# A change to a kernel

A Trainium2 kernel in raw Bass. Each change is traced through the code before it is run; then its result is given, and at the end why.

## The inputs

From the reference program:

~~~python
D_MODEL = 1024
BATCH = 1
SEQ = 2048
DEPTH = 1
HEAD_DIM = 64
MIX_WIDTH = D_MODEL
RWKV_WIDTH = MIX_WIDTH // 2
ATTN_WIDTH = MIX_WIDTH - RWKV_WIDTH
RWKV_HEADS = RWKV_WIDTH // HEAD_DIM
ATTN_Q_HEADS = ATTN_WIDTH // HEAD_DIM
ATTN_KV_HEADS = 2
ATTN_GROUP = ATTN_Q_HEADS // ATTN_KV_HEADS
DECAY_LORA = 64
ICLR_LORA = 64
GATE_LORA = 128
N_DIRS = 2
WINDOW = 128
BLOCK = 128
REL_BUCKETS = 32
REL_MAX_DIST = 128
D_FF = ((8 * D_MODEL // 3 + 127) // 128) * 128
CONV_WIDTH = 3
NORM_EPS = 1e-6
LNX_EPS = 64e-5
RWKV_SPLITS = [RWKV_WIDTH, 2 * RWKV_WIDTH, 3 * RWKV_WIDTH,
               3 * RWKV_WIDTH + DECAY_LORA, 3 * RWKV_WIDTH + DECAY_LORA + ICLR_LORA]
RWKV_COLS = 3 * RWKV_WIDTH + DECAY_LORA + ICLR_LORA + GATE_LORA
KV_COLS = ATTN_KV_HEADS * HEAD_DIM
ATTN_COLS = ATTN_WIDTH + 2 * KV_COLS
N_IN = RWKV_COLS + ATTN_COLS
kernel_name = "hybrid_rwkv7_swa_convglu_encoder"
_drawn_inputs = setup_inputs
def setup_inputs(seed: int = 0) -> dict:
    key = jax.random.key(seed)
    ks = jax.random.split(key, 26)
    L, C = DEPTH, RWKV_WIDTH
    nrm = lambda k, shape, s: jax.random.normal(k, shape, jnp.float32) * s
    return {
        "x": nrm(ks[0], (BATCH, SEQ, D_MODEL), 1.0),
        "g_mix": 1.0 + nrm(ks[1], (L, D_MODEL), 0.02),
        "w_in": nrm(ks[2], (L, D_MODEL, N_IN), D_MODEL ** -0.5),
        "mu_prev": jax.random.uniform(ks[3], (L, RWKV_COLS), jnp.float32, 0.0, 0.5),
        "mu_next": jax.random.uniform(ks[4], (L, RWKV_COLS), jnp.float32, 0.0, 0.5),
        "w0": jax.random.uniform(ks[5], (L, N_DIRS, C), jnp.float32, -6.5, -1.0),
        "w2": nrm(ks[6], (L, N_DIRS, DECAY_LORA, C), 0.1),
        "a0": nrm(ks[7], (L, N_DIRS, C), 0.3),
        "a2": nrm(ks[8], (L, N_DIRS, ICLR_LORA, C), 0.5 * ICLR_LORA ** -0.5),
        "g2": nrm(ks[9], (L, GATE_LORA, C), GATE_LORA ** -0.5),
        "k_k": 0.85 + nrm(ks[10], (L, C), 0.05),
        "k_a": 1.0 + nrm(ks[11], (L, C), 0.05),
        "r_k": nrm(ks[12], (L, RWKV_HEADS, HEAD_DIM), 0.1),
        "lnx_w": 1.0 + nrm(ks[13], (L, C), 0.02),
        "lnx_b": nrm(ks[14], (L, C), 0.01),
        "q_gain": 1.0 + nrm(ks[15], (L, HEAD_DIM), 0.02),
        "k_gain": 1.0 + nrm(ks[16], (L, HEAD_DIM), 0.02),
        "rel_bias": nrm(ks[17], (REL_BUCKETS, ATTN_Q_HEADS), 0.3),
        "sink": nrm(ks[18], (L, ATTN_Q_HEADS), 0.5),
        "w_out": nrm(ks[19], (L, MIX_WIDTH, D_MODEL), MIX_WIDTH ** -0.5),
        "g_ffn": 1.0 + nrm(ks[20], (L, D_MODEL), 0.02),
        "w_up": nrm(ks[21], (L, D_MODEL, 2 * D_FF), D_MODEL ** -0.5),
        "conv_w": nrm(ks[22], (L, CONV_WIDTH, 2 * D_FF), CONV_WIDTH ** -0.5),
        "conv_b": nrm(ks[23], (L, 2 * D_FF), 0.01),
        "w_down": nrm(ks[24], (L, D_FF, D_MODEL), D_FF ** -0.5),
    }
def setup_inputs(seed=0):
    import zlib
    import numpy as np
    out = dict(_drawn_inputs(seed))
    spreads = {}
    factors = {'g_mix': 3.504,
     'w2': 4.276,
     'lnx_w': 28.062,
     'lnx_b': 60.821,
     'q_gain': 8.0,
     'k_gain': 8.0,
     'rel_bias': 7.87,
     'sink': 8.0,
     'g_ffn': 12.647,
     'conv_b': 24.917}
    for name, (base, spread) in spreads.items():
        noise = np.random.default_rng([zlib.crc32(name.encode()), seed]).standard_normal(out[name].shape)
        drawn = base * np.exp(spread * noise) if base else spread * noise
        out[name] = __import__('jax').numpy.asarray(drawn.astype(out[name].dtype))
    for name, factor in factors.items():
        out[name] = (out[name] * factor).astype(out[name].dtype)
    return out
~~~

## The kernel

This version passes the check below. Parts that the changes do not touch are left out, as marked.

~~~python
from contextlib import ExitStack
import numpy as np
import concourse.bass as bass
from concourse import mybir
ALU = mybir.AluOpType
ACT = mybir.ActivationFunctionType
AX_X = mybir.AxisListType.X
F32 = mybir.dt.float32
F32R = mybir.dt.float32r
P = 128
T = 2048
DM = 1024
# ... lines 13 to 15 left out
HD = 64
# ... lines 17 to 20 left out
L = 64
NCH = T // L
# ... lines 23 to 32 left out
def columns_at(widths):
    at, out = 0, {}
    for name, n in widths.items():
        out[name] = (at, at + n)
        at += n
    return out, at
# ... lines 39 to 59 left out
def semaphores(nc, ctx, phase, names):
    return {n: ctx.enter_context(nc.semaphore(f"{phase}_{n}")) for n in names}
# ... lines 62 to 64 left out
def norm_programs(K, S, x, loaded, gain, sq, inv, scaled, p_ss, hi, lo):
    at = lambda t, k, n: t[:, k, n * NT:(n + 1) * NT]
    def act_program(act):
# ... lines 68 to 83 left out
        for n in range(TN):
            for k in range(KD):
# ... lines 86 to 91 left out
                K.nc.scalar.copy(at(hi, k, n), scaled[:, k % 2]).then_inc(S["high"], 1)
# ... lines 93 to 100 left out
    def dve_program(dve):
        def low(g):
            k, n = g % KD, g // KD
            dve.wait_ge(S["high"], g + 1)
            K.nc.vector.tensor_tensor(at(lo, k, n), scaled[:, k % 2], at(hi, k, n).bitcast(F32),
# ... lines 106 to 131 left out
        S = semaphores(nc, ctx, "start", ["const_in", "rb_in", "x_in0", "x_in1", "x_in2", "x_in3", "ones_set",
                                          "bias_row", "bias_copied", "bias_out"] + NORM_SEMAPHORES)
# ... lines 134 to 188 left out
def attn_project_block(nc, K):
    with ExitStack() as ctx:
        sb = lambda n, s, t=F32: ctx.enter_context(nc.sbuf_tensor("attn_project_" + n, s, t))
        ps = lambda n, s: ctx.enter_context(nc.psum_tensor("attn_project_" + n, s, F32))
        S = semaphores(nc, ctx, "attn_project", ["w_in", "w_hi", "w_lo", "projected", "squared", "copied",
                                                 "summed", "rooted", "inverted", "normed", "turned",
                                                 "v_copied"])
# ... lines 196 to 206 left out
        with nc.Block() as block:
# ... lines 208 to 214 left out
            def _(pe):
# ... lines 216 to 221 left out
                def turn_v(n):
# ... lines 223 to 225 left out
                    for t in range(NT // P):
                        mm = pe.transpose(p_v[:, n % 2, t], raw[:, n % 2, t * P:(t + 1) * P], K.const("ident"))
                    mm.then_inc(S["turned"], 1)
                for m in range(QK + 1):
                    for n in range(TN):
# ... lines 231 to 235 left out
                        toks = slice(n * NT, (n + 1) * NT)
                        for k in range(KD):
                            if n == 0:
                                pe.wait_ge(S["w_lo"], m * KD + k + 1)
                            mm = product(pe, p_proj[:, g % 2], w_hi[:, k], w_lo[:, k], K.h_hi[:, k, toks],
                                         K.h_lo[:, k, toks], k == 0, k == KD - 1)
                            if n == TN - 1 or k == KD - 1:
                                mm.then_inc(S["projected"], 1)
# ... lines 244 to 308 left out
def attention_block(nc, K):
    HH = AH // 2
    with ExitStack() as ctx:
        sb = lambda n, s: ctx.enter_context(nc.sbuf_tensor("attention_" + n, s, F32))
        ps = lambda n, s: ctx.enter_context(nc.psum_tensor("attention_" + n, s, F32))
        S = semaphores(nc, ctx, "attention", [
            "bias_in", "q_zeroed", "sink_neg", "scored", "biased", "max", "neg_max", "exped", "turned",
            "turned_copied", "weighed", "out_turned", "out_copied", "out_saved"]
            + [f"{n}{j}" for j in range(2) for n in ("q_staged", "sink_sub", "sink_exp", "den", "den_inv", "normed")])
# ... lines 318 to 345 left out
        with nc.Block() as block:
            @block.sync
            def _(sp):
                rows = K.bias_rows
                for h in range(AH):
                    src = bass.AP(rows.tensor, h * P * 512 + 127, [[511, P], [1, 3 * P]])
# ... lines 352 to 360 left out
            def _(pe):
# ... lines 362 to 369 left out
                def turn(b, h):
# ... lines 371 to 373 left out
                    for c in range(lo // P, hi // P):
                        mm = pe.transpose(p_t[:, h % 2, c * P:(c + 1) * P],
                                          s_sb[:, h % 4, c * P:(c + 1) * P], ident)
                    mm.then_inc(S["turned"], 1)
                def weigh(b, h):
# ... lines 379 to 383 left out
                    for c in range(lo // P, hi // P):
                        v = K.v_tok[:, bass.ds(b - 1 + c, 1), :].rearrange("p a d -> p (a d)")
                        mm = pe.matmul(p_o[:, j, h % HH, :], prob_t[:, h % 2, c, :], v,
                                       start=(c == lo // P), stop=(c == hi // P - 1))
                    mm.then_inc(S["weighed"], 1)
                def turn_out(b):
# ... lines 390 to 392 left out
                    for u in range(RU):
                        mm = pe.transpose(p_ot[:, u, :],
                                          o_sb[:, 2 * u:2 * u + 2, :].rearrange("p a d -> p (a d)"), ident)
                    mm.then_inc(S["out_turned"], 1)
# ... lines 397 to 408 left out
            def _(act):
                act.wait_ge(S["q_zeroed"], 1)
                def stage(b, j):
                    rows = slice(HD * j, HD * j + HD)
                    wait(act, "scored", b * AH - AH + HH * j + HH)
                    nc.scalar.activation(q_heads[rows, HH * j:HH * j + HH, :],
                                         K.qk[rows, 0:HH, bass.ds(b * P, P)], ACT.Copy,
# ... lines 416 to 422 left out
                def sink_exp(b, j):
                    half = slice(HH * j, HH * j + HH)
# ... lines 425 to 460 left out
            def _(dve):
# ... lines 462 to 465 left out
                def sink_sub(b, j):
                    half = slice(HH * j, HH * j + HH)
# ... lines 468 to 471 left out
                def norm(b, j):
                    half = slice(HH * j, HH * j + HH)
# ... lines 474 to 512 left out
def rwkv_project_block(nc, K):
    RKV = 3 * RU
    with ExitStack() as ctx:
        sb = lambda n, s, t=F32: ctx.enter_context(nc.sbuf_tensor("rwkv_project_" + n, s, t))
        S = semaphores(nc, ctx, "rwkv_project", ["padded", "keep_a", "keep_set", "w_in", "w_hi", "w_lo"]
                       + [f"{n}{b}" for b in range(2)
                          for n in ("projected", "copied", "mixed0", "mixed1", "mixed2", "stored")]
                       + ["lora_copied"])
# ... lines 521 to 526 left out
        p_proj = ctx.enter_context(nc.psum_tensor("p_rwkv", [P, 2, TN, NT], F32))
# ... lines 528 to 530 left out
        with nc.Block() as block:
# ... lines 532 to 558 left out
            def _(pe):
                def tile(g, b, first, last):
                    pe.wait_ge(S["w_lo"], g * 2 + b + 1)
                    for n in range(TN):
                        if not first:
                            pe.wait_ge(S[f"copied{b}"], (g - 1) * TN + n + 1)
                        toks = slice(n * NT, (n + 1) * NT)
                        for k in range(KD):
                            mm = product(pe, p_proj[:, b, n], w_hi[:, b, k], w_lo[:, b, k],
                                         K.h_hi[:, k, toks], K.h_lo[:, k, toks], k == 0, k == KD - 1)
                        mm.then_inc(S[f"projected{b}"], 1)
# ... lines 570 to 630 left out
def gates_block(nc, K):
    CN = NT // L
    with ExitStack() as ctx:
# ... lines 634 to 637 left out
        S = semaphores(nc, ctx, "gates", by_pe + by_act
                       + ["kk", "kn", "w_in", "k_in0", "k_in1", "saved0", "saved1"])
# ... lines 640 to 654 left out
        with nc.Block() as block:
# ... lines 656 to 678 left out
            def _(pe):
                prime(pe, [S["lora"], S["ss"]])
                pe.wait_ge(S["w_in"], 16)
                def body(n, b, i):
                    for u in range(RU):
# ... lines 684 to 688 left out
                        if u == 0:
                            done(pe, "sq", n)
                            free(pe, "log", n)
                            for v in range(RU):
                                mm = pe.matmul(p_ss[:, v], K.const("heads_ones"), sq[:, v], start=True,
                                               stop=True)
                            mm.then_inc(S["ss"], 1)
                over(pe, body)
            @block.scalar
            def _(act):
                act.dma_start(lora[:, :, :], K.d["lora"]).then_inc(S["w_in"], 16)
                act.sem_inc(S["sig"], 4)
                prime(act, [S[n] for n in by_act if n != "sig"])
                def body(n, b, i):
                    done(act, "kk", n)
                    free(act, "ss", n)
                    nc.scalar.activation(sq[:, :, :], kk[:, b], ACT.Square).then_inc(S["sq"], 1)
                    act.wait_ge(S[f"saved{b}"], i * 48 + 16)
                    for u in range(RU):
                        for j in range(4):
                            act.wait_ge(S["lora"], n * 4 * RU + u * 4 + j + 2)
                            to = out[:, b, :, RU * (j + j // 2) + u, :]
                            nc.scalar.activation(to, by_chunk(p_lora[:, j]), ACT.Sigmoid,
                                                 bias=K.vec("a0" if j % 2 else "w0",
                                                            (j // 2) * RU + u)).then_inc(S["sig"], 1)
                    act.preload_act_table_set("natural_log_exp_and_others")
                    done(act, "ss", n)
                    act.wait_ge(S["kn"], n + 2)
                    nc.scalar.activation(inv[:, :, :], p_ss[:, :, :], ACT.Ln, bias=K.vec("tiny")).then_inc(
                        S["log"], 1)
                    done(act, "log", n)
                    nc.scalar.activation(inv[:, :, :], inv[:, :, :], ACT.Exp, scale=-0.5).then_inc(
                        S["inv"], 1)
                over(act, body)
            @block.gpsimd
            def _(pool):
                prime(pool, [S["kk"]])
                def body(n, b, i):
                    pool.wait_ge(S[f"k_in{b}"], i * 16 + 16)
                    free(pool, "kn", n)
                    free(pool, "sq", n)
                    for u in range(RU):
                        op = nc.gpsimd.tensor_tensor(
                            by_chunk(kk[:, b, u]), keys[:, b, :, u, :],
                            K.vec("k_k", u).unsqueeze(2).to_broadcast([P, CN, L]), ALU.mult)
                    op.then_inc(S["kk"], 1)
                over(pool, body)
            @block.vector
            def _(dve):
                dve.sem_inc(S["kn"], 2)
                def body(n, b, i):
                    dve.wait_ge(S[f"saved{b}"], i * 48 + 16)
                    done(dve, "kk", n)
                    done(dve, "inv", n)
                    for u in range(RU):
                        op = nc.vector.tensor_tensor(out[:, b, :, 2 * RU + u, :], by_chunk(kk[:, b, u]),
                                                     by_chunk(inv[:, u]), ALU.mult)
                    op.then_inc(S["kn"], 1)
                over(dve, body)
        end_phase(nc, S)
def recurrence_block(nc, K):
    NL = len(LEVELS)
    ND = NL - 1
    NDT = NL - 2
    LAST = NCH - 1
    with ExitStack() as ctx:
        def sb(n, *s):
            return [ctx.enter_context(nc.sbuf_tensor(f"rec_{n}{d}", [P, *s], F32)) for d in range(2)]
        def sems(*names):
            return {n: [ctx.enter_context(nc.semaphore(f"rec_{n}{d}")) for d in range(2)] for n in names}
        dma = sems("rkv_in")
        by_pe = sems("ab", "ak", "a", "vbd", "bt", "kt", "p", "dm", "dtm", "x", "z", "u", "h", "y")
        by_dve = sems("scan", "a_t", "r_t", "b_bd", "k_bd", "dec_live", "rb", "d0", "d1", "rk", "akb", "bb",
                      "dt0", "dt1", "dup", "dtup", "uc", "h1", "h2", "y_add")
        by_act = sems("dec", "grow", "v_bd", "a_bd", "r_bd", "asb", "vb", "kb", "pb", "xs", "zs")
# ... lines 764 to 770 stand in the diff
        dec = sb("dec", RU, L + 1)
        grow = sb("grow", RU, L)
        b1 = sb("b1", RU, L)
        kd = sb("kd", RU, L)
        ar = sb("ar", RU, 2 * L)
        a_bd = sb("a_bd", RU, P)
        b_bd = sb("b_bd", RU, P)
        k_bd = sb("k_bd", RU, P)
        v_bd = sb("v_bd", RU, P)
        r_bd = sb("r_bd", RU, P)
        dec_live = sb("dec_live", RU)
        a_low = sb("a_low", RU, P)
        rb_bd = sb("rb_bd", RU, P)
        rk_bd = sb("rk_bd", RU, P)
        ak_bd = sb("ak_bd", RU, P)
        D = sb("D", RU, P)
        DT = sb("DT", RU, P)
        ct = sb("ct", NL, RU, P)
        vtok_bd = sb("vtok_bd", RU, P)
        btok_bd = sb("btok_bd", RU, P)
        ktok_bd = sb("ktok_bd", RU, P)
        pb = sb("pb", RU, P)
        xs = sb("xs", RU, P)
        us = sb("us", RU, P)
        H = sb("H", RU, P)
        mask_at, mask_cols = columns_at(MASK_COLS)
        masks = ctx.enter_context(nc.sbuf_tensor("rec_masks", [P, mask_cols], F32))
        mask_of = lambda n: masks[:, mask_at[n][0]:mask_at[n][1]]
        one_less_ka = ctx.enter_context(nc.sbuf_tensor("rec_oka", [P, RU], F32))
        bank = [[ctx.enter_context(nc.psum_tensor(f"rec_bank{j}{d}", [P, RU, P], F32)) for j in range(4)]
                for d in range(2)]
        turn = lambda ap, d: ap[:, :, ::-1] if d else ap
        over_units = lambda m: m.unsqueeze(1).to_broadcast([P, RU, m.shape[-1]])
        over_time = lambda v: v.unsqueeze(2).to_broadcast([P, RU, L])
        twice = lambda x: x.unsqueeze(2).to_broadcast([P, RU, 2, L])
        blocks2 = lambda m: m.rearrange("p (a t) -> p a t", a=2).unsqueeze(1).to_broadcast([P, RU, 2, L])
        halves2 = lambda x: x.rearrange("p u (a t) -> p u a t", a=2)
        R_, K_, V_ = (slice(RU * j, RU * j + RU) for j in range(3))
        group = lambda d, name: slice(RU * (GATES.index(name) - 2 * d), RU * (GATES.index(name) - 2 * d) + RU)
        decay_of = lambda d: gat[d][:, group(d, f"decay{d}")]
        iclr_of = lambda d: gat[d][:, group(d, f"iclr{d}")]
        kk_of = lambda d: gat[d][:, group(d, "kk")]
        HALVES = [(slice(64 * h, 64 * h + 64), slice(64 * h, 64 * h + 64)) for h in range(2)]
        def tokens(c, d):
            if d == 0:
                return bass.ds(c * L, L)
            return bass.ds((NCH - 1 - c) * L if isinstance(c, int) else c * -L + (NCH - 1) * L, L)
        def done(eng, name, d, c, j=0, per=1):
            eng.wait_ge(S[name][d], c * per + j + 2)
        def free(eng, name, d, c, j=0, per=1):
            eng.wait_ge(S[name][d], c * per + j + 1)
        def start_transpose(eng, tt, d, c):
            done(eng, "asb", d, c)
            eng.wait_ge(S["dm"][d], c * ND + 1)
            tt(DT[d][:, :, :], a_low[d][:, :, :], over_units(mask_of("pair_low2")), ALU.mult).then_inc(
                S["dt0"][d], 1)
            done(eng, "dt0", d, c)
            tt(DT[d][:, :, :], DT[d][:, :, :], over_units(K.const("ident")), ALU.add).then_inc(
                S["dt1"][d], 1)
        def chunks(eng, prep0, main):
            prep0(0)
            with eng.Fori(0, LAST) as c:
                main(c, True)
            main(LAST, False)
        with nc.Block() as block:
            @block.sync
            def _(sp):
                rkv_dram = K.rkv.rearrange("c p m t -> p c (m t)")
                gat_dram = K.gates.rearrange("c p m t -> p c (m t)")
                def load(c):
                    for d in range(2):
                        for n in ("v_bd", "scan", "kd", "b1", "r_t", "a_t"):
                            free(sp, n, d, c)
                        at = c if d == 0 else (NCH - 1 - c if isinstance(c, int) else c * -1 + (NCH - 1))
                        sp.dma_start(rkv[d][:, :, :].rearrange("p m t -> p (m t)"),
                                     rkv_dram[:, bass.ds(at, 1), :]).then_inc(S["rkv_in"][d], 16)
                        sp.dma_start(gat[d][:, :, :].rearrange("p m t -> p (m t)"),
                                     gat_dram[:, bass.ds(at, 1), 2 * d * RU * L:(2 * d + 3) * RU * L]).then_inc(
                            S["rkv_in"][d], 16)
                sp.dma_start(masks[:, :], K.d["masks"]).then_inc(init, 16)
                load(0)
                with sp.Fori(0, LAST) as c:
                    load(c + 1)
            @block.tensor
            def _(pe):
                for n in by_pe:
# ... lines 857 to 865 stand in the diff
                        mm = pe.transpose(to[:, u], x[:, u], ident)
                    return mm
                def main(c, nxt):
                    for d in range(2):
                        B = bank[d]
                        done(pe, "a_bd", d, c)
                        done(pe, "b_bd", d, c)
                        free(pe, "xs", d, c)
                        each(B[3], a_bd[d], b_bd[d]).then_inc(S["a"][d], 1)
# ... lines 875 to 884 stand in the diff
                    for d in range(2):
                        done(pe, "rb", d, c)
                        done(pe, "d0", d, c)
                        turned(bank[d][1], b_bd[d]).then_inc(S["bt"][d], 1)
                        done(pe, "rk", d, c)
                        done(pe, "akb", d, c)
                        turned(bank[d][2], k_bd[d]).then_inc(S["kt"][d], 1)
                        done(pe, "ct", d, c, 0, NL)
                        done(pe, "d1", d, c)
                        done(pe, "vb", d, c)
                        each(bank[d][0], ct[d][:, 0], D[d]).then_inc(S["p"][d], 1)
                    for l in range(NL):
                        if l > 0:
                            for d in range(2):
                                done(pe, "ct", d, c, l, NL)
                                done(pe, "dup", d, c, l - 1, ND)
                                each(bank[d][0], ct[d][:, l], D[d]).then_inc(S["p"][d], 1)
                        if l == 1:
                            for d in range(2):
# ... lines 904 to 912 stand in the diff
                                done(pe, "xs", d, c)
                                done(pe, "dtup", d, c, NDT - 1, NDT)
                                each(bank[d][2], D[d], xs[d]).then_inc(S["z"][d], 1)
                            for d in range(2):
                                done(pe, "pb", d, c, l, NL)
                                done(pe, "zs", d, c)
                                each(bank[d][0], pb[d], xs[d]).then_inc(S["u"][d], 1)
                            break
                        for d in range(2):
                            done(pe, "pb", d, c, l, NL)
                            if l == 0:
                                done(pe, "dt1", d, c)
                                done(pe, "bb", d, c)
                            else:
                                done(pe, "dtup", d, c, l - 1, NDT)
                            each(bank[d][1], DT[d], pb[d]).then_inc(S["dm"][d], 1)
                        if l < NDT:
                            for d in range(2):
                                if l == 0:
                                    done(pe, "kb", d, c)
                                each(bank[d][2], pb[d], DT[d]).then_inc(S["dtm"][d], 1)
# ... lines 934 to 951 stand in the diff
                    prime(act, S[n])
                act.wait_ge(init, INIT)
                def spread(dst, src):
                    for rows, cols in HALVES:
                        op = nc.scalar.copy(dst[rows, :, cols], src[rows])
                    return op
                def prep_decays(c, d):
                    done(act, "scan", d, c)
                    for n in ("a_t", "r_t", "dec_live"):
                        free(act, n, d, c)
                    nc.scalar.activation(dec[d][:, :, 1:L + 1], csum[d][:, :, :], ACT.Exp,
                                         scale=-KAPPA).then_inc(S["dec"][d], 1)
                    for n in ("b_bd", "k_bd"):
                        free(act, n, d, c)
                    nc.scalar.activation(grow[d][:, :, :], csum[d][:, :, :], ACT.Exp,
                                         scale=KAPPA).then_inc(S["grow"][d], 1)
                def prep_values(c, d):
                    act.wait_ge(S["rkv_in"][d], c * 32 + 32)
                    free(act, "vbd", d, c)
                    spread(v_bd[d], turn(rkv[d][:, V_], d)).then_inc(S["v_bd"][d], 1)
                def prep_spread(c, d):
                    done(act, "a_t", d, c)
                    free(act, "x", d, c)
                    spread(a_bd[d], ar[d][:, :, 0:L]).then_inc(S["a_bd"][d], 1)
                    done(act, "r_t", d, c)
                    free(act, "y", d, c)
                    spread(r_bd[d], ar[d][:, :, L:2 * L]).then_inc(S["r_bd"][d], 1)
                def main(c, nxt):
                    for d in range(2):
                        done(act, "a", d, c)
                        free(act, "ct", d, c, 0, NL)
                        free(act, "dt0", d, c)
                        nc.scalar.copy(a_low[d][:, :, :], bank[d][3][:, :, :]).then_inc(S["asb"][d], 1)
                        done(act, "vbd", d, c)
                        free(act, "y", d, c)
                        nc.scalar.copy(vtok_bd[d][:, :, :], bank[d][0][:, :, :]).then_inc(S["vb"][d], 1)
                    for d in range(2):
                        done(act, "kt", d, c)
                        free(act, "h", d, c)
                        nc.scalar.copy(ktok_bd[d][:, :, :], bank[d][2][:, :, :]).then_inc(S["kb"][d], 1)
                    for l in range(NL):
                        for d in range(2):
                            done(act, "p", d, c, l, NL)
                            if l == 0:
                                free(act, "u", d, c)
                            else:
                                done(act, "dm", d, c, l - 1, ND)
                            if 1 <= l <= NDT:
                                done(act, "dtm", d, c, l - 1, NDT)
                            nc.scalar.copy(pb[d][:, :, :], bank[d][0][:, :, :]).then_inc(S["pb"][d], 1)
                        if l == 1:
                            for d in range(2):
                                done(act, "x", d, c)
                                free(act, "u", d, c)
                                free(act, "uc", d, c)
                                nc.scalar.copy(xs[d][:, :, :], bank[d][3][:, :, :]).then_inc(S["xs"][d], 1)
                        if nxt:
                            for d in range(2):
                                if l == 1:
                                    prep_decays(c + 1, d)
                                if l == 2:
                                    prep_values(c + 1, d)
                    for d in range(2):
                        done(act, "z", d, c)
                        nc.scalar.copy(xs[d][:, :, :], bank[d][2][:, :, :]).then_inc(S["zs"][d], 1)
                    for d in range(2):
                        if nxt:
                            prep_spread(c + 1, d)
                def prep0(c):
                    for f in (prep_decays, prep_values, prep_spread):
                        for d in range(2):
                            f(c, d)
                chunks(act, prep0, main)
            @block.gpsimd
            def _(pool):
                for n in by_pool:
                    prime(pool, S[n])
                nc.gpsimd.memset(K.y[:, :, :], 0.0).then_inc(init, 1)
                pool.wait_ge(init, INIT)
                tt = nc.gpsimd.tensor_tensor
                def prep_iclr(c, d):
                    pool.wait_ge(S["rkv_in"][d], c * 32 + 32)
                    free(pool, "b_bd", d, c)
                    icl = turn(iclr_of(d), d)
                    tt(b1[d][:, :, :], icl, turn(kk_of(d), d), ALU.mult).then_inc(S["b1"][d], 1)
                    free(pool, "k_bd", d, c)
                    tt(kd[d][:, :, :], icl, over_time(K.vec("k_a")), ALU.mult).then_inc(S["t1"][d], 1)
                    done(pool, "t1", d, c)
                    tt(kd[d][:, :, :], kd[d][:, :, :], over_time(one_less_ka[:, :]), ALU.add).then_inc(
                        S["t2"][d], 1)
                    done(pool, "t2", d, c)
                    tt(kd[d][:, :, :], kd[d][:, :, :], turn(rkv[d][:, K_], d), ALU.mult).then_inc(
                        S["kd"][d], 1)
                def main(c, nxt):
                    for l in range(NL):
                        mask = mask_of("level_masks")[:, l * P:(l + 1) * P]
                        for d in range(2):
                            if l == 0:
                                done(pool, "asb", d, c)
                                pool.wait_ge(S["p"][d], c * NL + 1)
                            tt(ct[d][:, l], a_low[d][:, :, :], over_units(mask), ALU.mult).then_inc(
                                S["ct"][d], 1)
                            if l == 0 and d == 0:
                                start_transpose(pool, tt, d, c)
                        if nxt and l == 2:
                            for d in range(2):
                                prep_iclr(c + 1, d)
                def prep0(c):
                    for d in range(2):
                        prep_iclr(c, d)
                chunks(pool, prep0, main)
            @block.vector
            def _(dve):
                for n in by_dve:
                    prime(dve, S[n])
                for d in range(2):
# ... lines 1068 to 1073 stand in the diff
                tt = nc.vector.tensor_tensor
                def prep_scan(c, d):
                    dve.wait_ge(S["rkv_in"][d], c * 32 + 32)
                    free(dve, "grow", d, c)
                    for u in range(RU):
                        x = decay_of(d)[:, u]
                        op = nc.vector.tensor_tensor_scan(csum[d][:, u], mask_of("ones_row"),
                                                          x[:, ::-1] if d else x, 0.0, ALU.mult, ALU.add)
                    op.then_inc(S["scan"][d], 1)
                def prep_scaled(c, d):
                    done(dve, "dec", d, c)
                    for n in ("ak", "a_bd", "r_bd"):
                        free(dve, n, d, c)
                    nc.vector.scalar_tensor_tensor(out=ar[d][:, :, 0:L], in0=turn(kk_of(d), d), scalar=-1.0,
                                                   in1=dec[d][:, :, 0:L], op0=ALU.mult,
                                                   op1=ALU.mult).then_inc(S["a_t"][d], 1)
                    tt(ar[d][:, :, L:2 * L], turn(rkv[d][:, R_], d), dec[d][:, :, 1:L + 1],
                       ALU.mult).then_inc(S["r_t"][d], 1)
                    for n in ("grow", "b1", "kd"):
                        done(dve, n, d, c)
                    free(dve, "bt", d, c)
                    for rows, cols in HALVES:
                        op = tt(b_bd[d][rows, :, cols], b1[d][rows], grow[d][rows], ALU.mult)
                    op.then_inc(S["b_bd"][d], 1)
                    free(dve, "kt", d, c)
                    for rows, cols in HALVES:
                        op = tt(k_bd[d][rows, :, cols], kd[d][rows], grow[d][rows], ALU.mult)
                    op.then_inc(S["k_bd"][d], 1)
                def main(c, nxt):
                    ident = over_units(K.const("ident"))
                    for d in range(2):
                        free(dve, "h2", d, c)
                        nc.vector.tensor_copy(dec_live[d][:, :], dec[d][:, :, L]).then_inc(
                            S["dec_live"][d], 1)
                    for d in range(2):
                        B1, B2 = bank[d][1], bank[d][2]
                        done(dve, "ab", d, c)
                        free(dve, "u", d, c)
                        tt(halves2(D[d]), twice(B1[:, :, 0:L]), blocks2(mask_of("pair_up2")),
                           ALU.mult).then_inc(S["d0"][d], 1)
                        done(dve, "d0", d, c)
                        tt(D[d][:, :, :], D[d][:, :, :], ident, ALU.add).then_inc(S["d1"][d], 1)
                        free(dve, "y", d, c)
                        tt(halves2(rb_bd[d]), twice(B1[:, :, L:]), blocks2(mask_of("incl2")),
                           ALU.mult).then_inc(S["rb"][d], 1)
                        done(dve, "ak", d, c)
                        tt(halves2(rk_bd[d]), twice(B2[:, :, L:]), blocks2(mask_of("incl2")),
                           ALU.mult).then_inc(S["rk"][d], 1)
                        free(dve, "x", d, c)
                        tt(halves2(ak_bd[d]), twice(B2[:, :, 0:L]), blocks2(mask_of("strict2")),
                           ALU.mult).then_inc(S["akb"][d], 1)
                        if d == 1:
                            start_transpose(dve, tt, d, c)
                    for d in range(2):
                        done(dve, "bt", d, c)
                        free(dve, "h", d, c)
                        nc.vector.tensor_copy(btok_bd[d][:, :, :], bank[d][1][:, :, :]).then_inc(
                            S["bb"][d], 1)
                    for l in range(ND):
                        for d in range(2):
                            done(dve, "dm", d, c, l, ND)
                            tt(D[d][:, :, :], bank[d][1][:, :, :], D[d][:, :, :], ALU.add).then_inc(
                                S["dup"][d], 1)
                        if l < NDT:
                            for d in range(2):
                                done(dve, "dtm", d, c, l, NDT)
                                tt(DT[d][:, :, :], bank[d][2][:, :, :], DT[d][:, :, :], ALU.add).then_inc(
                                    S["dtup"][d], 1)
# ... lines 1142 to 1147 left out
                    for d in range(2):
                        done(dve, "u", d, c)
                        free(dve, "y", d, c)
                        tt(us[d][:, :, :], bank[d][0][:, :, :], xs[d][:, :, :], ALU.add).then_inc(S["uc"][d], 1)
                    for d in range(2):
                        done(dve, "y", d, c)
                        to = K.y[:, :, tokens(c, d)]
                        done(dve, "h", d, c)
                        tt(H[d][:, :, :], bank[d][1][:, :, :], H[d][:, :, :], ALU.add).then_inc(
                            S["h1"][d], 1)
                        for rows, cols in HALVES:
                            op = tt(to[rows], turn(bank[d][2][rows, :, cols], d), to[rows], ALU.add)
# ... lines 1160 to 1162 left out
                        tt(H[d][:, :, :], H[d][:, :, :],
# ... lines 1164 to 1169 left out
                chunks(dve, prep0, main)
        end_phase(nc, {(n, d): s[d] for n, s in S.items() for d in range(2)} | {"i": init})
def finish_rwkv_block(nc, K):
    STEPS = TN * RU
    with ExitStack() as ctx:
        sb = lambda n, s: ctx.enter_context(nc.sbuf_tensor("finish_" + n, s, F32))
        ps = lambda n, s: ctx.enter_context(nc.psum_tensor("finish_" + n, s, F32))
        S = semaphores(nc, ctx, "finish", [
            "mean", "square_mean", "dot", "gate", "centred", "norm0", "key3", "bonus", "with_bonus", "done",
            "squared", "log", "inv", "norm1", "key1", "key0", "key2", "attn_in", "w_in", "rkv_in0",
            "rkv_in1", "rest"])
# ... lines 1181 to 1197 left out
        toks = lambda n: slice(n * NT, (n + 1) * NT)
        loaded = lambda eng, n: eng.wait_ge(S[f"rkv_in{n % 2}"], 48 * (n // 2 + 1))
        with nc.Block() as block:
            @block.sync
            def _(sp):
                for n in range(TN):
                    at = slice(n * (NT // L), (n + 1) * (NT // L))
                    for name in ("bonus", "key3", "key2", "key0"):
                        done(sp, name, (n - 1) * RU - 1)
                    sp.dma_start(rkv[:, n % 2].rearrange("p c m t -> p c (m t)"),
                                 K.rkv.rearrange("c p m t -> p c (m t)")[:, at, :]).then_inc(
                        S[f"rkv_in{n % 2}"], 16)
                    for d in range(2):
                        g = GATES.index(f"iclr{d}") * RU * L
                        sp.dma_start(icl[:, n % 2, d].rearrange("p c m t -> p c (m t)"),
                                     K.gates.rearrange("c p m t -> p c (m t)")[:, at, g:g + RU * L]).then_inc(
# ... lines 1214 to 1307 left out
def out_project_block(nc, K):
    MP = KD // 2
    with ExitStack() as ctx:
        sb = lambda n, s, t=F32: ctx.enter_context(nc.sbuf_tensor("out_" + n, s, t))
        S = semaphores(nc, ctx, "out", ["w_in0", "w_in1", "x_in", "w_hi", "w_lo", "mix_hi", "mix_lo",
                                        "summed", "added", "saved"])
# ... lines 1314 to 1319 left out
        p_o = ctx.enter_context(nc.psum_tensor("out_p", [P, 2, TN, NT], F32))
        mix = lambda k: K.y[:, k] if k < RU else K.attn[:, k - RU]
        steps = [(mp, k) for mp in range(MP) for k in range(KD)]
        with nc.Block() as block:
# ... lines 1324 to 1341 left out
            def _(pe):
                for g, (mp, k) in enumerate(steps):
# ... lines 1344 to 1346 left out
                    for i in range(2):
                        for n in range(TN):
                            if k == 0 and mp >= 1:
                                pe.wait_ge(S["added"], ((mp - 1) * 2 + i) * TN + n + 1)
                            toks = slice(n * NT, (n + 1) * NT)
# ... lines 1352 to 1364 left out
            def _(dve):
# ... lines 1366 to 1375 left out
                for g, (mp, k) in enumerate(steps):
                    if g + 1 < len(steps):
                        split(g + 1)
                    if k == KD - 1:
                        dve.wait_ge(S["x_in"], 16 * (mp + 1))
                        for i in range(2):
                            for n in range(TN):
                                dve.wait_ge(S["summed"], g * SUMS + i * TN + n + 1)
                                toks = slice(n * NT, (n + 1) * NT)
# ... lines 1385 to 1387 left out
def second_norm_block(nc, K):
    with ExitStack() as ctx:
        sb = lambda n, s: ctx.enter_context(nc.sbuf_tensor("norm2_" + n, s, F32))
        S = semaphores(nc, ctx, "norm2", NORM_SEMAPHORES)
        sq = sb("sq", [P, 2, NT])
        inv = sb("inv", [P, 2, NT])
        p_ss = ctx.enter_context(nc.psum_tensor("norm2_p", [P, 2, NT], F32))
# ... lines 1395 to 1407 left out
def up_block(nc, K):
    with ExitStack() as ctx:
# ... lines 1410 to 1413 left out
        S = semaphores(nc, ctx, "up", by_dve + by_act + by_pe + ["w_in", "w_hi", "w_lo", "padded", "saved"])
# ... lines 1415 to 1420 left out
        p_u = ctx.enter_context(nc.psum_tensor("up_p", [P, 2, TN, NT], F32))
# ... lines 1422 to 1428 left out
        with nc.Block() as block:
# ... lines 1430 to 1449 left out
            def _(pe):
                prime(pe, [S[n] for n in by_pe])
                def body(j, last):
                    for half, c in enumerate("gv"):
                        pe.wait_ge(S["w_lo"], j * 2 + half + 1)
                        for n in range(TN):
                            toks = slice(n * NT, (n + 1) * NT)
                            pe.wait_ge(S["copied_" + c], j * TN + n + 1)
                            for k in range(KD):
                                mm = product(pe, p_u[:, half, n], w_hi[:, half, k], w_lo[:, half, k],
                                             K.h_hi[:, k, toks], K.h_lo[:, k, toks], k == 0, k == KD - 1)
                            mm.then_inc(S["proj_" + c], 1)
# ... lines 1462 to 1523 left out
def down_block(nc, K):
    SLOTS = FT // 2
    with ExitStack() as ctx:
        sb = lambda n, s, t=F32: ctx.enter_context(nc.sbuf_tensor("down_" + n, s, t))
        S = semaphores(nc, ctx, "down", [f"w_in{k}" for k in range(FT)] + [f"act_in{k}" for k in range(SLOTS)]
                       + ["x_in", "w_hi", "w_lo", "act_hi", "act_lo", "summed", "added", "saved"])
# ... lines 1530 to 1532 left out
        at = sb("act", [P, SLOTS, NT])
# ... lines 1534 to 1545 left out
        with nc.Block() as block:
            @block.sync
            def _(sp):
                sp.sem_inc(S["saved"], 16)
                def load_act(first, k):
                    sp.dma_start(at[:, k % SLOTS], act_dram[:, k, bass.ds(first, NT)]).then_inc(
# ... lines 1552 to 1579 left out
            def _(pe):
                def body(n, last):
                    for k in range(FT):
# ... lines 1583 to 1585 left out
                        for m in range(KD):
                            if k == 0:
                                pe.wait_ge(S["added"], n * KD + m + 1)
                            cols = slice(m * P, (m + 1) * P)
                            product(pe, p_d[:, m], w_hi[:, b, cols], w_lo[:, b, cols], at_hi[:, b],
# ... lines 1591 to 1593 left out
            def _(act):
                act.sem_inc(S["summed"], 2 * KD)
                def split(n, k):
# ... lines 1597 to 1600 left out
                    nc.scalar.copy(at_hi[:, k % 2], at[:, k % SLOTS]).then_inc(S["act_hi"], 1)
# ... lines 1602 to 1609 left out
            def _(dve):
                dve.sem_inc(S["added"], KD)
                def split(n, k):
# ... lines 1613 to 1616 left out
                    nc.vector.tensor_tensor(at_lo[:, k % 2], at[:, k % SLOTS], at_hi[:, k % 2].bitcast(F32),
# ... lines 1618 to 1635 left out
def build(nc, d, out):
# ... lines 1637 to 1643 left out
    K.bias_rows = nc.dram_tensor("bias_rows", [AH, P, 512], F32, kind=d["_scratch"]).ap()
    K.rkv = nc.dram_tensor("rkv_chunks", [NCH, P, 3 * RU, L], F32, kind=d["_scratch"]).ap()
    K.gates = nc.dram_tensor("gate_chunks", [NCH, P, len(GATES) * RU, L], F32, kind=d["_scratch"]).ap()
# ... lines 1647 to 1657 left out
def phases(nc, K):
    hold = lambda n, s, t=F32, side="left": nc.sbuf_tensor(n, s, t, side=side)
    wide = [P, KD, T]
    right = ExitStack()
    with hold("h_hi", wide, F32R) as K.h_hi, hold("h_lo", wide, F32R) as K.h_lo:
# ... lines 1663 to 1670 left out
    with hold("y", [P, RU, T]) as K.y:
        recurrence_block(nc, K)
        with hold("attn", [P, RU, T]) as K.attn:
            finish_rwkv_block(nc, K)
            right.close()
            K.x2 = right.enter_context(hold("x2", wide, F32, "right"))
            out_project_block(nc, K)
    with hold("h2_hi", wide, F32R) as K.h_hi, hold("h2_lo", wide, F32R) as K.h_lo:
# ... lines 1679 to 1682 left out
def kernel(**inputs):
# ... lines 1684 to 1691 left out
    def tiles(w, cols):
        w = w[:, cols]
# ... lines 1694 to 1716 left out
    laid = dict(
# ... lines 1718 to 1720 left out
        w_attn=tiles(w_in, _np.concatenate([qk_cols, rcols + 640 + _np.arange(128)])), w_rwkv=tiles(w_in, slice(0, rcols)),
        rel_bias=g["rel_bias"], lora=lora, g2=g["g2"][0],
        w_out=tiles(g["w_out"][0], slice(None)),
        w_up=_np.stack([tiles(w_up[:, :FT * 128], slice(None)), tiles(w_up[:, FT * 128:], slice(None))],
# ... lines 1725 to 1736 left out
~~~

## The check

Each version is built for the chip and then run in the instruction-level simulator with its race detector on. The run must end, and the outputs must be finite and agree with the reference within bounds. A version can fail by a data race, a semaphore race, a deadlock, NaN or inf, wrong values, a read of memory that it has not written, or a refusal by the build. The simulator fills memory that was never written with NaN and refuses most reads of bytes that still belong to an earlier tile.

## Change 1, to the kernel above

~~~diff
--- before.py
+++ after.py
@@ -764,7 +764,7 @@
         by_pool = sems("b1", "t1", "t2", "kd", "ct")
         S = {**dma, **by_pe, **by_dve, **by_act, **by_pool}
         init = ctx.enter_context(nc.semaphore("rec_init"))
-        INIT = 14 + 16
+        INIT = 14 + 16 + 8
         rkv = sb("rkv", 3 * RU, L)
         gat = sb("gat", 3 * RU, L)
         csum = sb("csum", RU, L)
@@ -857,9 +857,14 @@
                     prime(pe, S[n])
                 pe.wait_ge(init, INIT)
                 ident = K.const("ident")
-                def each(to, lhs, rhs):
+                def head_pair(to, lhs, rhs, start, stop, wide=False):
+                    for rows, cols in HALVES:
+                        at = slice(0, P) if wide else cols
+                        mm = pe.matmul(to[rows, at], lhs[rows, cols], rhs[rows, at], start=start, stop=stop)
+                    return mm
+                def each(to, lhs, rhs, wide=False):
                     for u in range(RU):
-                        mm = pe.matmul(to[:, u], lhs[:, u], rhs[:, u], start=True, stop=True)
+                        mm = head_pair(to[:, u], lhs[:, u], rhs[:, u], True, True, wide)
                     return mm
                 def turned(to, x):
                     for u in range(RU):
@@ -875,10 +880,10 @@
                         for n in ("a_t", "r_t"):
                             done(pe, n, d, c)
                         free(pe, "h1", d, c)
-                        each(B[1], b_bd[d], ar[d]).then_inc(S["ab"][d], 1)
+                        each(B[1], b_bd[d], ar[d], wide=True).then_inc(S["ab"][d], 1)
                         done(pe, "k_bd", d, c)
                         free(pe, "y_add", d, c)
-                        each(B[2], k_bd[d], ar[d]).then_inc(S["ak"][d], 1)
+                        each(B[2], k_bd[d], ar[d], wide=True).then_inc(S["ak"][d], 1)
                         done(pe, "v_bd", d, c)
                         free(pe, "uc", d, c)
                         turned(B[0], v_bd[d]).then_inc(S["vbd"][d], 1)
@@ -904,9 +909,8 @@
                                 free(pe, "h2", d, c)
                                 done(pe, "asb", d, c)
                                 for u in range(RU):
-                                    pe.matmul(bank[d][3][:, u], a_bd[d][:, u], H[d][:, u], start=True, stop=False)
-                                    mm = pe.matmul(bank[d][3][:, u], ak_bd[d][:, u], vtok_bd[d][:, u],
-                                                   start=False, stop=True)
+                                    head_pair(bank[d][3][:, u], a_bd[d][:, u], H[d][:, u], True, False)
+                                    mm = head_pair(bank[d][3][:, u], ak_bd[d][:, u], vtok_bd[d][:, u], False, True)
                                 mm.then_inc(S["x"][d], 1)
                         if l == NL - 1:
                             for d in range(2):
@@ -934,18 +938,18 @@
                     for d in range(2):
                         done(pe, "uc", d, c)
                         for u in range(RU):
-                            pe.matmul(bank[d][1][:, u], btok_bd[d][:, u], us[d][:, u], start=True, stop=False)
-                            mm = pe.matmul(bank[d][1][:, u], ktok_bd[d][:, u], vtok_bd[d][:, u], start=False,
-                                           stop=True)
+                            head_pair(bank[d][1][:, u], btok_bd[d][:, u], us[d][:, u], True, False)
+                            mm = head_pair(bank[d][1][:, u], ktok_bd[d][:, u], vtok_bd[d][:, u], False, True)
                         mm.then_inc(S["h"][d], 1)
                         done(pe, "r_bd", d, c)
                         for u in range(RU):
                             to = bank[d][2][:, u]
-                            pe.matmul(to, H[d][:, u], r_bd[d][:, u], start=True, stop=False)
-                            pe.matmul(to, vtok_bd[d][:, u], rk_bd[d][:, u], start=False, stop=False)
-                            mm = pe.matmul(to, us[d][:, u], rb_bd[d][:, u], start=False, stop=True)
+                            head_pair(to, H[d][:, u], r_bd[d][:, u], True, False)
+                            head_pair(to, vtok_bd[d][:, u], rk_bd[d][:, u], False, False)
+                            mm = head_pair(to, us[d][:, u], rb_bd[d][:, u], False, True)
                         mm.then_inc(S["y"][d], 1)
-                chunks(pe, lambda c: None, main)
+                for c in range(NCH):
+                    main(c, c < LAST)
             @block.scalar
             def _(act):
                 for n in by_act:
@@ -1068,6 +1072,8 @@
                     for t in (a_bd, b_bd, k_bd, v_bd, r_bd, H):
                         nc.vector.memset(t[d][:, :, :], 0.0).then_inc(init, 1)
                     nc.vector.memset(dec[d][:, :, 0:1], 1.0)
+                    for j in range(4):
+                        nc.vector.memset(bank[d][j][:, :, :], 0.0).then_inc(init, 1)
                 nc.vector.tensor_scalar(one_less_ka[:, :], K.vec("k_a"), -1.0, 1.0, ALU.mult,
                                         ALU.add).then_inc(init, 1)
                 dve.wait_ge(init, INIT)
~~~

### Trace

1. The diff, hunk by hunk.
- `INIT` goes from 30 to 38 on semaphore `rec_init`.
- New `head_pair`: two matmuls per unit, on partitions 0:64 and 64:128. `each` calls it; `wide` selects all 128 columns of `to` and `rhs`.
- `ab` (bank 1) and `ak` (bank 2) become `wide=True`.
- The `x` group (bank 3) becomes two `head_pair` calls.
- The `h` group (bank 1) and the `y` group (bank 2) become `head_pair` calls; the TensorE loop is unrolled over `range(NCH)`.
- VectorE zeroes `bank[d][j]`, 8 memsets, each adding 1 to `init`.

2. Does `init` reach 38? The sources are the masks DMA 16, the GpSimd memset of `K.y` 1, the VectorE SBUF memsets 2 × 6 = 12 and `one_less_ka` 1, which gives 30, the old constant. Eight more make 38, the only total that meets `wait_ge(init, INIT)`. TensorE waits for 38 before its first matmul, so the PSUM memsets are complete by then. An fp32 VectorE write to PSUM is a legal 4-byte write. With RU = 4 (512 channels over 128 partitions), a bank tile is 4 × 128 × 4 = 2048 bytes, one bank, and the 8 tiles are unchanged.

3. The unrolled loop. `chunks` ran `main` for c = 0..30 in `Fori` and then `main(31)`. The new loop runs c = 0..31 with `nxt` true up to 30. Each `then_inc` still fires once per group, on the last matmul, so `done` still waits for c·per + j + 2. The counts match those of the other engines.

4. Operand shapes. For h = 1, `lhs[64:128, 64:128]` has K = 64 and M = 64, `rhs[64:128, at]` starts at partition 64, and `to[64:128, at]` starts at partition 64. The row tile is 64 and the column tile is 64; both are allowed start positions.

5. Do the two halves collide in PSUM? They are different row tiles writing one bank with no semaphore between them. The Trainium skill, PSUM — Partial Sum Buffer, quotes AWS that different row tiles may not access one bank at once, and gives the measured error for the same bank × quadrant. Here h = 0 writes quadrants 0–1 and h = 1 writes quadrants 2–3, and unit u+1's h = 0 uses the same row tile as unit u's h = 0. No bank × quadrant has two row tiles from these matmuls. By the stricter AWS wording a bank conflict stays possible, from the first `a` group on. This point remains open.

6. Written-bits. In `x` for unit u, the first pair has `start=True`: h = 0 clears quadrants 0–1, h = 1 clears quadrants 2–3 only. The second pair accumulates on bits that its own half just set. Unit u+1's start clears the bits of unit u after that unit has finished. The diagonal blocks sum correctly, in `h` and `y` too.

7. What the narrow form leaves behind. The old 128×128 matmul wrote exact zeros into the off-diagonal blocks (rows 0:64 × columns 64:128 and the mirror) on every product, because both operands were block-diagonal. The narrow form never writes those blocks. The same skill page states that a first matmul clears bits, not data, so the old bytes stay readable. The memsets zero them once. The question is whether any later write puts nonzero data there.

8. Bank 0 receives `turned(B[0], v_bd[d])`, a full transpose of a block-diagonal matrix, which gives zero off-diagonals. The narrow `p` and `u` leave them zero. Bank 3 receives only narrow `a` and `x`, so it keeps the memset zeros. Both banks are clean.

9. Banks 1 and 2, chunk 0. The wide `ab` writes `B[1][0:64, u, 0:128]`: columns 64:128 hold the product with the r half of `ar`, which is nonzero. Rows 64:128, columns 0:64 are nonzero likewise. Afterwards `turned(bank[d][1], b_bd[d])` and `turned(bank[d][2], k_bd[d])` overwrite each unit's full 128×128 with transposes of matrices whose off-diagonals are the memset zeros. VectorE writes `b_bd` and `k_bd` only at `[rows, :, cols]`, so those zeros hold. The off-diagonals are zero again before `dm`, `dtm`, `z`, `h` and `y`. This order repeats in every chunk: c = 0, c = 15 and c = 31 all run wide, then transpose, then narrow.

10. Full-tile readers. `tt(D, bank[1], D, add)` after `dm` adds zero off the diagonal, and `DT` from bank 2 does the same. The copy of `xs` from bank 2 after `z` carries zeros, and `H += bank[1]` after `h` adds zeros. `y` is read at `bank[d][2][rows, :, cols]` only. The TensorE consumers now read only the diagonal blocks of their SBUF operands, apart from the wide `ar`, which was dense before as well.

11. Was every old left operand block-diagonal, so that dropping the cross terms is exact? `a_low` comes from bank 3, which is block-diagonal, so `ct` and `DT` are too. `D`, `rb_bd`, `rk_bd` and `ak_bd` are `twice(...)` times `pair_up2`, `incl2` or `strict2`. The contents of these masks are left out. With `twice`, both column halves carry the same values, so only the mask separates the heads. The old full products contracted over all 128 partitions, and keeping heads apart required zeros off the diagonal there. For wide `ab`, old output row m < 64 summed `b_bd[k, m]·ar[k, n]` over k with `b_bd[k ≥ 64, m < 64]` = 0, which equals the new sum over k < 64.

12. Ordering around the new stream. The increment sits on the last matmul of each group, and the Trainium skill, TensorE: Matmul & The Clock Gate, states that matmuls start and end in program order, tiled ones included. So `a`, `ab`, `x`, `h` and `y` still signal whole groups. No wait was removed. The neighbours of the PSUM memsets on VectorE touch other memory, and the first ScalarE or VectorE read of any bank follows a TensorE semaphore raised after `init` reached 38.

13. Weighing. The semaphore totals agree, every bank byte is written before it is read, the written-bits stay per half, and the stale wide data is erased by the transposes. The riskiest new data access is the full-tile read of bank 1 in `tt(D[d], bank[d][1], D[d], ALU.add)`, closed by `turned(bank[d][1], b_bd[d])`. The one remaining risk is step 5: two row tiles writing one bank unsynchronised. The disjoint quadrants argue against a conflict, but a check made by whole bank would report it at the first `a` group. No fault is certain on the printed lines, so the forecast is a pass, with a bank conflict as the main alternative.

Verdict before the run: it passes the check (chance of passing: 60 in 100).

### Result

The version passed the check. It also gave the right result on a Trainium2 chip.

## Why change 1 passed

A near version read memory that it had not written, or went out of bounds:

~~~text
RuntimeError: Attempt to read data for psum tensor rec_bank30 (id: 16) accessed memory that's potentially conflicting with
  - gates_p_lora (line 635, 
~~~

From that version to this one:

~~~diff
--- before.py
+++ after.py
@@ -765,5 +765,5 @@
         S = {**dma, **by_pe, **by_dve, **by_act, **by_pool}
         init = ctx.enter_context(nc.semaphore("rec_init"))
-        INIT = 14 + 16
+        INIT = 14 + 16 + 8
         rkv = sb("rkv", 3 * RU, L)
         gat = sb("gat", 3 * RU, L)
@@ -949,5 +949,6 @@
                             mm = head_pair(to, us[d][:, u], rb_bd[d][:, u], False, True)
                         mm.then_inc(S["y"][d], 1)
-                chunks(pe, lambda c: None, main)
+                for c in range(NCH):
+                    main(c, c < LAST)
             @block.scalar
             def _(act):
@@ -1072,4 +1073,6 @@
                         nc.vector.memset(t[d][:, :, :], 0.0).then_inc(init, 1)
                     nc.vector.memset(dec[d][:, :, 0:1], 1.0)
+                    for j in range(4):
+                        nc.vector.memset(bank[d][j][:, :, :], 0.0).then_inc(init, 1)
                 nc.vector.tensor_scalar(one_less_ka[:, :], K.vec("k_a"), -1.0, 1.0, ALU.mult,
                                         ALU.add).then_inc(init, 1)
~~~

The weak spot is the narrow `head_pair`: `to[rows, at]` writes only two 64×64 diagonal blocks per unit, while ScalarE copies whole tiles, `nc.scalar.copy(a_low[d][:, :, :], bank[d][3][:, :, :])`. In the kernel before the change, the full 128×128 matmul wrote every byte that this copy reads. Bank 3 now gets only the narrow `a` and `x` products, so the sole writer of its off-diagonal blocks is `nc.vector.memset(bank[d][j][:, :, :], 0.0).then_inc(init, 1)`. `INIT = 14 + 16 + 8` makes TensorE wait for all 8 memsets (38).

The near version lacks both lines. It also keeps TensorE on `chunks`; the unrolled loop issues the same matmuls, so it writes none of the skipped blocks. Its message names `rec_bank30`, which is `bank[0][3]`, conflicting with `gates_p_lora`. The refused read is likely that `a_low` copy, the tile's first reader. The deciding rule comes from the message: the simulator refuses most reads of bytes that still belong to an earlier tile, a ScalarE copy's among them. The Trainium skill, PSUM — Partial Sum Buffer, agrees that a first matmul clears bits, not data.

Banks 1 and 2 are fully written by the wide `ab` and `ak`, and bank 0 by `turned`, before any read, so only bank 3 likely needs its memset (not run). On a chip the stale blocks would likely feed no matmul, since `head_pair` reads only diagonal blocks of `ct`, `DT` and `xs` (not run).

The trace in hindsight. The forecast was right. Steps 7 and 8 decided it: bank 3's off-diagonal blocks depend on the memsets, ordered by step 2's count of 38. Step 10 is false in "read only the diagonal blocks of their SBUF operands": `turned` still reads all 128×128 of `v_bd`, `b_bd` and `k_bd`. Step 7 is false in "on every product, because both operands were block-diagonal": `ab` and `ak` had the dense `ar` on the right, so their old off-diagonal blocks were not zero, as step 9 itself says of the wide form. Step 13 named bank 1 as the riskiest access; the near run points to bank 3. Step 2 inferred RU = 4, and step 11 rested on the left-out mask contents. Step 5's doubt about two row tiles in one bank is settled for the checker, and the chip result was right with the halves in separate quadrants.

To carry over. When a matmul is narrowed to write only part of a PSUM tile, list every ScalarE or VectorE read of that tile. For each read that still covers the whole tile, find the instruction that writes the skipped bytes under that tile's name and the semaphore total that orders it first.
